# A change to a kernel

A Trainium2 kernel in Tile for eight cores. Each change is traced through the code before it is run; then its result is given, and at the end why.

## The inputs

From the reference program:

~~~python
D_MODEL = 1024
BATCH = 1
SEQ = 512
DEPTH = 2
GRID_W = 64
CTX_LEN = 256
N_EVEN = (DEPTH + 1) // 2
N_ODD = DEPTH // 2
HEAD_DIM = 64
ATT_HEADS = D_MODEL // (2 * HEAD_DIM)
KV_HEADS = ATT_HEADS // 4
Q_DIM = ATT_HEADS * HEAD_DIM
KV_DIM = KV_HEADS * HEAD_DIM
ATT_COLS = Q_DIM + 2 * KV_DIM
WINDOW = 128
BLOCK = 128
SPAN = BLOCK + 2 * WINDOW
AXIS_DIM = HEAD_DIM // 2
ROPE_BASE = 10000.0
RWKV_N = 64
RWKV_HEADS = D_MODEL // (2 * RWKV_N)
RWKV_DIM = RWKV_HEADS * RWKV_N
DECAY_LORA = 64
ICLR_LORA = 64
GATE_LORA = 128
RWKV_COLS = 3 * RWKV_DIM + DECAY_LORA + ICLR_LORA + GATE_LORA
RWKV_SPLITS = [RWKV_DIM, 2 * RWKV_DIM, 3 * RWKV_DIM,
               3 * RWKV_DIM + DECAY_LORA, 3 * RWKV_DIM + DECAY_LORA + ICLR_LORA]
IN_COLS = ATT_COLS + RWKV_COLS
FOURIER_GROUPS = 4
D_FF = 4 * D_MODEL
N_MOD = 6
NORM_EPS = 1e-6
GN_EPS = 64e-5
NEG_INF = -1e30
kernel_name = "hybrid_swa_rwkv7_fnet_dit"
~~~

The reference program's inputs, by name, type and shape, before any split over the cores:

~~~text
x: bfloat16 [1, 512, 1024]
c: bfloat16 [1, 1024]
ctx: bfloat16 [1, 256, 1024]
c_ctx: bfloat16 [1024]
ada_w: bfloat16 [2, 1024, 6144]
ada_b: bfloat16 [2, 6144]
norm1_g: bfloat16 [2, 1024]
norm2_g: bfloat16 [2, 1024]
mix_w_in: bfloat16 [1, 1024, 2560]
mix_w_out: bfloat16 [1, 1024, 1024]
attn_sink: bfloat16 [1, 8]
shift_mu_prev: bfloat16 [1, 1792]
shift_mu_next: bfloat16 [1, 1792]
decay_w0: bfloat16 [1, 2, 512]
decay_w2: bfloat16 [1, 2, 64, 512]
iclr_a0: bfloat16 [1, 2, 512]
iclr_a2: bfloat16 [1, 2, 64, 512]
gate_g2: bfloat16 [1, 128, 512]
key_kk: bfloat16 [1, 512]
key_ka: bfloat16 [1, 512]
bonus_rk: bfloat16 [1, 8, 64]
lnx_g: bfloat16 [1, 512]
lnx_b: bfloat16 [1, 512]
fourier_w_out: bfloat16 [1, 1024, 1024]
mlp_w1: bfloat16 [2, 1024, 4096]
mlp_w2: bfloat16 [2, 4096, 1024]
final_g: bfloat16 [1024]
~~~

## The kernel

This version passes the check below. Parts that the changes do not touch are left out, as marked.

~~~python
import math
from contextlib import ExitStack
import numpy as np
import ml_dtypes
import concourse.bass as bass
import concourse.tile as tile
from concourse import mybir
from concourse.kernels.custom_comms.mesh import (
    tile_mesh_allgather_device,
    tile_mesh_alltoall_device,
)
BF = mybir.dt.bfloat16
F32 = mybir.dt.float32
ALU = mybir.AluOpType
AF = mybir.ActivationFunctionType
AX = mybir.AxisListType
ALL = ("core_a", "core_b", "hbm")
G8 = [list(range(8))]
NEG = -1.0e30
def input_shard_spec():
    return {
        "c": (None, ALL),
        "c_ctx": (ALL,),
        "ada_w": (None, ALL, None),
        "attn_sink": (None, ALL),
        "decay_w0": (None, None, ALL),
        "decay_w2": (None, None, None, ALL),
        "iclr_a0": (None, None, ALL),
        "iclr_a2": (None, None, None, ALL),
        "gate_g2": (None, None, ALL),
        "key_kk": (None, ALL),
        "key_ka": (None, ALL),
        "bonus_rk": (None, ALL, None),
        "lnx_g": (None, ALL),
        "lnx_b": (None, ALL),
        "fourier_w_out": (None, None, ALL),
        "mlp_w1": (None, None, ALL),
        "mlp_w2": (None, ALL, None),
    }
def _consts():
    i = np.arange(128)
    eye = np.eye(128)
    same = (i[:, None] // 64) == (i[None, :] // 64)
    cols = {}
    cols["ident"] = eye
    sel = np.zeros((128, 34))
    for h in range(2):
        base = h * 17
        pick = [0, 1, 2, 7, 8, 9, 3 + h, 5 + h, 10 + h, 12 + h, 18, 19, 20, 21, 22, 14 + h, 16 + h]
        for j, r in enumerate(pick):
            sel[r, base + j] = 1.0
    cols["sel"] = sel
    cols["ones"] = np.ones((128, 128))
    cols["_a"] = np.zeros((128, 0))
    fold = lambda m: m[:, 0:64] + m[:, 64:128]
    cols["negi4"] = np.tile(fold(-eye), (1, 4))
    cols["blk1"] = same * 1.0
    rot = np.zeros((128, 128))
    for m in range(128):
        if m % 32 < 16:
            rot[m + 16, m] = -1.0
        else:
            rot[m - 16, m] = 1.0
    cols["rot"] = rot
    sh = np.zeros((128, 64))
    sh[64 + np.arange(64), np.arange(64)] = 1.0
    cols["shift"] = sh
    mi = i % 64
    lev = []
    for b in range(6):
# ... lines 71 to 73 left out
        fwd = blk & (t2[:, None] == 1) & (t2[None, :] == 0)
        lev.append(np.concatenate([fold(-(fwd * 1.0) - eye), fold(-(fwd.T * 1.0) - eye)], axis=1))
    cols["lev"] = np.concatenate(lev, axis=1)
    s, t = i[:, None], i[None, :]
    gm = []
    for d in range(2):
        strict = same & ((s < t) if d == 0 else (s > t))
        incl = same & ((s <= t) if d == 0 else (s >= t))
        gm.append(np.concatenate([fold(strict * 1.0), fold(incl * 1.0)], axis=1))
    cols["gm"] = np.concatenate(gm, axis=1)
    cols["mge"] = np.where(s >= t, 0.0, NEG)
    cols["mle"] = np.where(s <= t, 0.0, NEG)
    off, parts, o = {}, [], 0
    for k, v in cols.items():
        off[k] = (o, o + v.shape[1])
        o += v.shape[1]
        parts.append(v)
    cb = np.concatenate(parts, axis=1).astype(ml_dtypes.bfloat16)
    half = (i >= 64).astype(np.float64)
    al = -math.exp(-0.5)
    f = np.zeros((128, 8))
    f[:, 0] = np.where(half == 0, al, -al)
    f[:, 1] = -f[:, 0]
    f[:, 2] = al
    f[:, 4] = 1e-6
    f[:, 5] = 1e-12
    f[:, 6] = 64e-5
    f[:, 7] = 0.0
    tt = np.arange(512)
    inv = 10000.0 ** (-np.arange(0, 32, 2, dtype=np.float64) / 32)
    ang = np.zeros((128, 512))
    for m in range(128):
        pos = (tt // 64) if (m % 64) < 32 else (tt % 64)
        ang[m] = pos * inv[m % 16]
    cf = np.concatenate([f, np.cos(ang), np.sin(ang)], axis=1).astype(np.float32)
    a512 = 2 * np.pi * ((tt[:, None] * tt[None, :]) % 512) / 512
    hh, rr, jj = np.meshgrid(np.arange(2), np.arange(8), np.arange(32), indexing="ij")
    perm = (64 * rr + 32 * hh + jj).reshape(-1)
    ct = (np.stack([np.cos(a512), -np.sin(a512)]) / math.sqrt(512))[:, perm][:, :, perm]
    c2 = np.arange(256)
    a256 = 2 * np.pi * ((c2[:, None] * c2[None, :]) % 256) / 256
    cc = np.stack([np.cos(a256), np.sin(a256)]) / 16.0
    return cb, off, cf, ct.astype(ml_dtypes.bfloat16), cc.astype(ml_dtypes.bfloat16)
def bc(ap, n):
    return ap.unsqueeze(len(ap.shape)).to_broadcast([*ap.shape, n])
def bcm(ap, n):
    a = ap.unsqueeze(1)
    return a.to_broadcast([ap.shape[0], n, *ap.shape[1:]])
def kernel(tc: tile.TileContext, ins: dict, outs: list) -> None:
    nc = tc.nc
    pid = nc.partition_id()
    cb_np, off, cf_np, ct_np, cc_np = _consts()
    cb_d = nc.inline_tensor(cb_np, name="cb_c")
    cf_d = nc.inline_tensor(cf_np, name="cf_c")
    ct_d = nc.inline_tensor(ct_np, name="ct_c")
    cc_d = nc.inline_tensor(cc_np, name="cc_c")
    with (
        tc.psum_pool(name="psp", bufs=8) as psp,
        nc.allow_low_precision(reason="bf16 operands"),
        nc.allow_non_contiguous_dma(reason="column loads"),
        ExitStack() as top,
    ):
        _body(tc, nc, ins, outs, pid, off, cb_d, cf_d, ct_d, cc_d, psp, top)
def _body(tc, nc, ins, outs, pid, off, cb_d, cf_d, ct_d, cc_d, psp, top):
    v, s, g, pe = nc.vector, nc.scalar, nc.gpsimd, nc.tensor
    def pool(st, name):
        return st.enter_context(tc.sbuf_pool(name=name, bufs=1, reuse_waits="tile"))
    poolP = pool(top, "P")
    stM, stZ = ExitStack(), ExitStack()
# ... lines 143 to 145 left out
    def T(name, shape, dt=F32, tag=None, bufs=None):
        if tag:
            return cur[0].tile(shape, dt, name=name, tag=tag, bufs=bufs)
        return cur[0].tile(shape, dt, name=name)
    def TP(name, shape, dt=F32):
        return poolP.tile(shape, dt, name=name)
    def TM(name, shape, dt=F32, tag=None, bufs=None):
        if tag:
            return poolM.tile(shape, dt, name=name, tag=tag, bufs=bufs)
        return poolM.tile(shape, dt, name=name)
    def poolZ_tile(name, shape, dt=F32):
        return poolZ.tile(shape, dt, name=name)
    def F7(name):
        return poolM.tile([128, 768], F32, name=name, tag="f7", bufs=5)
    def PS(shape, dt=F32):
        return psp.tile(shape, dt, name="ps", tag="ps", bufs=5)
    def PA(shape, dt=F32):
        return psp.tile(shape, dt, name="pa", tag="pa", bufs=3)
    def mm(out, lhsT, rhs, start=True, stop=True):
        return pe.matmul(out, lhsT, rhs, start=start, stop=stop, skip_group_check=True)
    sy = nc.sync
    streams = iter(range(100))
    cT = poolZ_tile("cT", [128, 2], BF)
    xin = poolZ_tile("xin", [128, 6, 1024], BF)
    W = poolZ_tile("W", [128, 8, 384], BF)
    WA = TM("WA", [128, 8, 128], BF)
    WG = TM("WG", [128, 8, 128], BF)
# ... lines 173 to 176 left out
    sy.dma_start(out=aw[0][:], in_=ins["ada_w"][0][:, 0:2048])
    sy.dma_start(out=cT[:, 0:1], in_=ins["c"][0].unsqueeze(1))
    sy.dma_start(out=cT[:, 1:2], in_=ins["c_ctx"][:].unsqueeze(1))
    for P in range(6):
        if P == 2:
            CB = T("CB", list(cb_d.shape), BF)
            na = off["_a"][1]
            sy.dma_start(out=CB[:, 0:na], in_=cb_d[:, 0:na])
        src = ins["ctx"][0, P * 128 : (P + 1) * 128, :] if P < 2 else ins["x"][0, (P - 2) * 128 : (P - 1) * 128, :]
        sy.dma_start(out=xin[:, P], in_=src)
    def cst(name):
        a, b = off[name]
        return CB[:, a:b]
    ident, ones, blk1 = cst("ident"), cst("ones"), cst("blk1")
    wsrc = ins["mix_w_in"][0].rearrange("(k p) c -> p k c", p=128)
    grow = poolZ_tile("grow", [16, 128], BF)
# ... lines 193 to 196 left out
    mp, mn = ins["shift_mu_prev"][0], ins["shift_mu_next"][0]
    r_ = 0
    for src in (mp, mn):
        sy.dma_start(out=rows[r_ : r_ + 3, :], in_=src[0:1536].rearrange("(s h) -> s h", s=3)[:, bass.ds(pid * 64, 64)])
        sy.dma_start(out=rows[r_ + 3 : r_ + 7, :], in_=src[1536:1792].rearrange("(s h) -> s h", s=4))
        r_ += 7
    sy.dma_start(out=W[:, :, 128:256], in_=wsrc[:, :, 2304:2432])
    sy.dma_start(out=rows[14:16, :], in_=ins["decay_w0"][0])
# ... lines 205 to 215 left out
    CF = T("CF", list(cf_d.shape), F32)
    sy.dma_start(out=CF[:, 0:8], in_=cf_d[:, 0:8])
    fA, fN, fS, _, _, eps12, epsg = (CF[:, j : j + 1] for j in range(7))
    COS, SIN = CF[:, 8:520], CF[:, 520:1032]
    NV = 17
    wo = T("wo", [128, 8, 1024], BF)
    fw = T("fw", [128, 8, 128], BF)
    CC = T("CC", [128, 2, 2, 256], BF)
    w1, w2 = [None, None], [None, None]
    def load_mlp(l):
        w1[l] = T(f"w1_{l}", [128, 8, 512], BF)
        w2[l] = T(f"w2_{l}", [128, 4, 1024], BF)
        s1 = ins["mlp_w1"][l].rearrange("(k p) f -> p k f", p=128)
        s2_ = ins["mlp_w2"][l].rearrange("(f p) d -> p f d", p=128)
        for h in range(2):
            sy.dma_start(out=w1[l][:, 4 * h : 4 * h + 4], in_=s1[:, 4 * h : 4 * h + 4])
        for h in range(2):
            sy.dma_start(out=w2[l][:, 2 * h : 2 * h + 2], in_=s2_[:, 2 * h : 2 * h + 2])
    warm = TP("warm", [128, 1])
    v.memset(warm[:], 1.0)
# ... lines 236 to 251 left out
    m0g = poolZ_tile("m0g", [128, 8, 32])
    tile_mesh_allgather_device(tc, m0g[:], m0s[:], "R p f -> S p R f", replica_groups=G8, stream=next(streams))
    pv = PA([128, 112], BF)
    pe.transpose(pv[:, 0:16], grow[:], ident[0:16, 0:16])
    pe.transpose(pv[:, 16:112], abrow[:], ident[0:96, 0:96])
    gv = T("gv", [128, 40])
    ab = T("ab", [128, 96])
    msq = poolZ_tile("msq", [128, 8])
    ri = poolZ_tile("ri", [128, 6])
    def sumsq(P, c0_, c1_, j, act):
        if act:
            s.activation(sq[:, c0_:c1_], xin[:, P, c0_:c1_], AF.Square, scale=1.0 / 32, accum_out=msq[:, j : j + 1])
        else:
            v.tensor_tensor_reduce(sq2[:, c0_:c1_], xin[:, P, c0_:c1_], xin[:, P, c0_:c1_], 1.0 / 1024, 0.0, ALU.mult, ALU.add, msq[:, j : j + 1])
    pts = [(PS if k < 5 else PA)([128, 6, 128], BF) for k in range(8)]
    for pp in range(3):
        P0, P1 = 2 * pp, 2 * pp + 1
        sumsq(P0, 0, 1024, P0, pp == 2)
        if pp < 2:
            sumsq(P1, 0, 1024, P1, True)
        else:
            sumsq(P1, 0, 640, P1, True)
            sumsq(P1, 640, 1024, 6, False)
            v.tensor_tensor(msq[:, 5:6], msq[:, 5:6], msq[:, 6:7], op=ALU.add)
        s.activation(ri[:, P0 : P1 + 1], msq[:, P0 : P1 + 1], AF.Sqrt, bias=epsn)
        v.reciprocal(ri[:, P0 : P1 + 1], ri[:, P0 : P1 + 1])
        for P in (P0, P1):
            v.tensor_scalar(xin[:, P], xin[:, P], ri[:, P : P + 1], None, op0=ALU.mult)
            for k in range(8):
                pe.transpose(pts[k][:, P, :], xin[:, P, k * 128 : (k + 1) * 128], ident)
    s.copy(gv[:, 0:16], pv[:, 0:16])
    s.copy(ab[:], pv[:, 16:112])
# ... lines 284 to 291 left out
    xo = TM("xo", [64, 1024], BF)
# ... lines 293 to 306 left out
        src = ins["mix_w_out"][0][512 * h : 512 * h + 512, :].rearrange("(r j) n -> j r n", j=64)
# ... lines 308 to 324 left out
    if True:
# ... lines 326 to 330 left out
        GT = TM("GT", [128, 12, 128], BF)
        g.memset(GT[:], 0.0)
        QA = TM("QA", [128, 512], BF)
        KA = TM("KA", [128, 769], BF)
# ... lines 335 to 338 left out
        RT = TM("RT", [128, 2, 4, 128], BF)
        g.memset(RT[:], 0.0)
        SS = TM("SS", [128, 12, 64], BF)
# ... lines 342 to 359 left out
    def zmm(c, lo, hi):
        ps = PS([128, hi - lo])
        for k in range(8):
            mm(ps[:], (WA[:, k] if c == 0 else WG[:, k] if c == 640 else W[:, k, c - 128 : c]), hT[:, k, lo:hi], start=k == 0, stop=k == 7)
        return ps
    CTX = ((0, 256), (256, 768))
# ... lines 366 to 372 left out
        hp = slice(0, 64) if i == 3 else slice(64, 128)
# ... lines 374 to 377 left out
    def raw(c, lo, hi, o):
        ps = zmm(c, lo, hi)
        s.copy(o[:, lo:hi], ps[:])
    def shift_pe(zb, lo, hi, i):
        n = hi - lo
        ps = PS([128, n])
        mm(ps[:], dg[:, i], zb[:, lo:hi], stop=False)
        mm(ps[:, 1:n], dg[:, i + 1], zb[:, lo : hi - 1], start=False, stop=False)
        mm(ps[:, 0 : n - 1], dg[:, i + 2], zb[:, lo + 1 : hi], start=False, stop=True)
        return ps
# ... lines 388 to 391 left out
    ps = [zmm(256, lo, hi) for lo, hi in CTX]
# ... lines 393 to 395 left out
        ps = shift_pe(zlb, lo, hi, 0)
# ... lines 397 to 399 left out
    ps = zmm(128, 0, 256)
# ... lines 401 to 403 left out
        ps = PA([128, hi - lo])
# ... lines 405 to 408 left out
        ps = (PS if lo else PA)([128, hi - lo])
# ... lines 410 to 413 left out
        ps = zmm(128, 256, 768)
# ... lines 415 to 417 left out
    D = TM("D", [128, 12, 66])
# ... lines 419 to 428 left out
    eR = poolM.tile([128, 512], F32, name="eR", tag="f7", bufs=5)
# ... lines 430 to 432 left out
    for ps, lo, hi in pss_:
        s.activation(sa[:, lo:hi], ps[:], AF.Tanh, bias=vch[:, 0:1], scale=0.5)
    s.activation(c64(eI[:]), D[:, :, 1:65], AF.Exp, scale=fN)
    KR = TM("KR", [128, 6, 256], BF)
# ... lines 437 to 441 left out
    ps = PA([128, 6])
# ... lines 443 to 449 left out
    def uid(P, d):
        return d * 6 + P
    EP = [slice(0, 64), slice(64, 128)]
    gmc = cst("gm").rearrange("p (d a n) -> p d a n", d=2, a=2)
    MN = TM("MN", [128, 2, 6, 64], BF)
    MR = TM("MR", [128, 2, 4, 64], BF)
# ... lines 456 to 461 left out
    def gram(out, lhs, roff, d, p0, mask, PX, u0):
        n = 6 - p0
        ps = PX([128, n, 64])
        for P in range(p0, 6):
            for e in range(2):
                o_ = roff + 64 * e
                mm(ps[EP[e], P - p0], lhs[EP[d], P * 128 + 64 * e : P * 128 + 64 * e + 64], KR[EP[d], P, o_ : o_ + 64])
        v.tensor_tensor(out[:, u0 : u0 + n], ps[:], mask, op=ALU.mult)
# ... lines 470 to 488 left out
    def shift_v():
        for lo, hi in CTX:
            s.copy(zvb[:, lo:hi], shift_pe(zVb, lo, hi, 9)[:])
    def shift_r():
        ps = shift_pe(zRb, 256, 768, 6)
        v.tensor_tensor(KR[:, 2:6, 128:256], p2(ps[:]), p2(eR[:]), op=ALU.mult)
        v.scalar_tensor_tensor(rk[hi_], ps[hi_], vc[hi_, 12:13], k2[hi_, 256:768], op0=ALU.mult, op1=ALU.mult)
    def shift_g():
        s.activation(sgt[:], shift_pe(zGb, 256, 768, 12)[:], AF.Tanh, scale=0.5)
    def after(i, f):
        with tc.issue_after(i.ins):
            f()
# ... lines 501 to 511 left out
    GD = [(0, 0, 0, 0), (0, 0, 1, 1), (1, 1, 1, 1)]
# ... lines 513 to 563 left out
    def rotary():
        pr = PA([128, 512])
        mm(pr[:], cst("rot"), zA[:, 256:768])
        t1 = poolM.tile([128, 512], F32, name="t1", tag="f7", bufs=5)
        t2 = poolM.tile([128, 512], F32, name="t2", tag="f7", bufs=5)
        g.tensor_tensor(t1[:], zA[:, 256:768], COS, op=ALU.mult)
        v.tensor_tensor(t2[:], pr[:], SIN, op=ALU.mult)
        v.tensor_tensor(qk[:], t1[:], t2[:], op=ALU.add)
    def keys():
        ps = PA([64, 256])
        mm(ps[:], cst("shift"), zA[:, 0:256])
        s.copy(KA[lo_, 0:256], ps[:])
        ps = PA([64, 512])
        mm(ps[:], cst("shift"), qk[:])
        s.copy(KA[lo_, 256:768], ps[:])
# ... lines 579 to 581 left out
        ps = PA([128, 384])
# ... lines 583 to 589 left out
        ps = PA([128, 256])
        mm(ps[:], q, KA[lo_, 0:256])
        v.tensor_reduce(mx[:, b, 1:2], ps[:], axis=AX.X, op=ALU.max)
    def max_rows():
        mxx = T("mxx", [128, 4])
        v.tensor_tensor(mxx[:], mx[:, :, 0], mx[:, :, 1], op=ALU.max)
        v.tensor_scalar(ngm[:], mxx[:], sk8[:], -1.0, op0=ALU.max, op1=ALU.mult)
        pr = PA([128, 512])
        for b in range(4):
            mm(pr[64:65, b * 128 : (b + 1) * 128], ngm[:, b : b + 1], ident)
        s.copy(QA[64:65, :], pr[64:65, :])
# ... lines 601 to 617 left out
        ps = PA([1, 512])
        mm(ps[:], KA[0:97, 768:769], QA[0:97, :])
        s.activation(psk[0:1, :], ps[:], AF.Exp, scale=0.125)
    def weighted():
        po = PA([128, 4, 65])
        for b in range(4):
            qs = slice(b * 128, (b + 1) * 128)
            for j in range(2):
                mm(po[:, b], pcx[:, j, qs], Vt[:, j, 0, :], start=j == 0, stop=False)
            mm(po[:, b, 64:65], psk[0:1, qs], ones[0:1, 0:1], start=False, stop=False)
            kbs = [kb for kb in (b - 1, b, b + 1) if 0 <= kb < 4]
            for kb in kbs:
                o_ = (b - max(kb - 1, 0)) * 128
                mm(po[:, b], pl[:, kb, o_ : o_ + 128], Vt[:, 2 + kb, 0, :], start=False, stop=kb == kbs[-1])
        return po
# ... lines 633 to 638 left out
    Gr = T("Gr", [128, 8, 2, 64], BF)
    def transposed(src, each):
        for h in range(3):
            ps = PA([128, 2, 128], BF)
            for q in range(2):
                pe.transpose(ps[:, q, :], src(2 * h + q), ident)
            each(h, ps)
    def rh_evac(h, ps):
        dst = RHu[:].rearrange("p (d a) n -> p d a n", d=2)[:, :, 2 * h : 2 * h + 2, 0:64]
        s.copy(dst, ps[:].rearrange("p q (d n) -> p d q n", d=2))
    def bn_evac(h, ps):
        for q in range(2):
            s.activation(Bn[:, 2 * h + q], ps[:, q], AF.Identity, scale=nn2[:, 2 * h + q : 2 * h + q + 1])
    m1s = [TP("m1sa", [128, 32]), TP("m1sb", [128, 48])]
    m1g = [TP("m1ga", [128, 8, 32]), TP("m1gb", [128, 8, 48])]
    def m1_part(i):
        m1 = PA([128, 16])
        for j in range(16):
            mm(m1[:, j : j + 1], aw[i + 1][:, j * 128 : (j + 1) * 128], sil[:, 0:1])
        o = m1s[0][:, 16 * i : 16 * i + 16] if i < 2 else m1s[1][:, 16 * i - 32 : 16 * i - 16]
        s.copy(o, m1[:])
    def m1_gather(i):
        tile_mesh_allgather_device(tc, m1g[i][:], m1s[i][:], "R p f -> S p R f", replica_groups=G8, stream=next(streams))
    def readout_grams():
        for d in range(2):
            gram(Gr[:, :, 0], Bc, 128, d, 2, MR[:, d], PA, 4 * d)
        for d in range(2):
            gram(Gr[:, :, 1], Kd, 128, d, 2, bcm(gmc[:, d, 1], 4), PA, 4 * d)
# ... lines 667 to 674 left out
        py = PA([128, 4, 64])
# ... lines 676 to 716 left out
    transposed(lambda P: Bc[:, P * 128 : (P + 1) * 128], bn_evac)
    transposed(lambda P: Kd[:, P * 128 : (P + 1) * 128], lambda h, ps: s.copy(Kt[:, 2 * h : 2 * h + 2], ps[:]))
    unit = [(P, d) for d in range(2) for P in range(6)]
    for gi in range(3):
        ps = PA([128, 4, 64])
        for j in range(4):
            u = 4 * gi + j
            for ep in EP:
                mm(ps[ep, j], Ak[ep, u], Vt[ep, unit[u][0], 1, 0:64])
        s.copy(RHu[:, 4 * gi : 4 * gi + 4, 64:128], ps[:])
    l_ = level_t(4)
    max_rows()
# ... lines 729 to 733 left out
    WU = T("WU", [128, 12, 128], BF)
    for gi in range(3):
        ps = PS([128, 4, 128])
        for j in range(4):
            for ep in EP:
                mm(ps[ep, j], Ttc[gi][ep, j], RHu[ep, 4 * gi + j])
        (v.tensor_copy if gi == 1 else s.copy)(WU[:, 4 * gi : 4 * gi + 4], ps[:])
    Hs = poolM.tile([128, 12, 64], F32, name="Hs", tag="f7", bufs=5)
    slotR = [1, 0, 5, 4, 3, 2]
    for e in range(2):
        ep = slice(64 * e, 64 * e + 64)
        i64 = ident[ep, ep]
        for d in range(2):
            dp = slice(64 * d, 64 * d + 64)
            par = e if d == 0 else 1 - e
            pg = PS([128, 6, 64])
            ph = PS([128, 6, 64])
            for P in range(6):
                j, u = (P if d == 0 else slotR[P]), uid(P, d)
                mm(pg[dp, j], WU[ep, u, 0:64], Bn[ep, P, dp], stop=False)
                mm(pg[dp, j], i64, i64, start=False, stop=True)
                mm(ph[dp, j], Bn[ep, P, dp], WU[ep, u, 64:128], stop=False)
                mm(ph[dp, j], Kt[ep, P, dp], Vt[ep, P, 1, 0:64], start=False, stop=True)
            s.copy(GT[dp].rearrange("p (a b) n -> p a b n", b=2)[:, :, par, 64 * d : 64 * d + 64], pg[dp])
            edv = ed[dp].rearrange("p (a b) -> p a b", b=2)[:, :, par]
            v.tensor_tensor(Hs[dp].rearrange("p (a b) n -> p a b n", b=2)[:, :, par, :], ph[dp], bc(edv, 64), op=ALU.mult)
    v.tensor_copy(SS[:, 1], Hs[:, 0])
    for i in range(1, 11):
        ps = PS([128, 64])
        mm(ps[:], GT[:, i], SS[:, i])
        v.scalar_tensor_tensor(SS[:, i + 1], ps[:], ed[:, i : i + 1], Hs[:, i], op0=ALU.mult, op1=ALU.add)
    py = readout_first()
    pb2 = PA([128, 512])
# ... lines 767 to 771 left out
    Gs = T("Gs", [128, 512])
    s.activation(Gs[hi_], pg2[hi_], AF.Identity, scale=vc[hi_, 13:14])
    Bs = T("Bs", [128, 512])
    v.scalar_tensor_tensor(Bs[hi_], bo[hi_], vc[hi_, 14:15], pg2[hi_], op0=ALU.add, op1=ALU.mult)
    scores()
    pv = PA([128, 24], BF)
    pe.transpose(pv[:], grow2[:], ident[0:24, 0:24])
    v.tensor_copy(gv[:, 16:40], pv[:])
    md = TP("md", [128, 80])
    def md_part(i):
        a_, n_ = (0, 32) if i == 0 else (32, 48)
        v.tensor_reduce(md[:, a_ : a_ + n_], m1g[i][:].rearrange("p r f -> p f r"), axis=AX.X, op=ALU.add)
        v.tensor_tensor(md[:, a_ : a_ + n_], md[:, a_ : a_ + n_], ab[:, 16 + a_ : 16 + a_ + n_], op=ALU.add)
    def sc_part(nm, a, gq):
        t_ = TP(nm, [128, 8])
        v.scalar_tensor_tensor(t_[:], md[:, a : a + 8], 1.0, gv[:, gq : gq + 8], op0=ALU.add, op1=ALU.mult)
        return t_[:]
    gt1 = [md[:, 0:8], md[:, 48:56]]
    sh2 = [md[:, 8:16], md[:, 56:64]]
    gt2 = [md[:, 24:32], md[:, 72:80]]
    sh11 = md[:, 32:40]
    def mult8(nm, a_, b_):
        o = TP(nm, [128, 8])
        v.tensor_tensor(o[:], a_, b_, op=ALU.mult)
        return o[:]
    one = TP("one", [1, 1])
    v.memset(one[:], 1.0)
    gfin = gv[:, 32:40]
    shb = TP("shb", [128, 3, 8], BF)
    md_part(0)
    s20 = sc_part("s20", 16, 16)
    gs = [mult8("gs0", gt1[0], s20)]
    v.tensor_copy(shb[:, 0], sh2[0])
    def shift_bias(l):
        ps = PA([128, 4])
        for f in range(4):
            for k in range(8):
                mm(ps[:, f : f + 1], w1[l][:, k, f * 128 : (f + 1) * 128], shb[:, l, k : k + 1], start=k == 0, stop=k == 7)
        o = TP(f"sb{l}", [128, 4])
        v.tensor_copy(o[:], ps[:])
        return o
    for P in range(2, 6):
        for e in range(2):
            j = 2 * (P - 2) + e
            es = slice(64 * e, 64 * e + 64)
            mm(py[es, P - 2], RT[:, 0, P - 2, es], SS[:, 4 + j], start=False, stop=False)
            last_py = mm(py[es, P - 2], RT[:, 1, P - 2, es], SS[:, 11 - j], start=False, stop=True)
    cat = T("cat", [128, 512], BF)
    with tc.issue_after(last_py.ins):
        po = weighted()
    bst = T("bst", [128, 4, 6])
    mv = T("mv", [128, 4, 2])
    for P in range(4):
        v.bn_stats(bst[:, P], py[:, P])
    s.activation(warm[:], bst[:, 0, 0:1], AF.Sqrt, scale=0.0, bias=epsn)
    for P in range(4):
        v.bn_aggr(mv[:, P], bst[:, P])
    sd = T("sd", [128, 4])
    s.activation(sd[:], mv[:, :, 1], AF.Sqrt, bias=epsg)
    v.reciprocal(sd[:], sd[:])
    nmd = T("nmd", [128, 4])
    v.scalar_tensor_tensor(nmd[:], mv[:, :, 0], -1.0, sd[:], op0=ALU.mult, op1=ALU.mult)
    yts = [T("yta", [128, 2, 64], BF), T("ytb", [128, 2, 64], BF)]
    for P in range(4):
        if P % 2:
            s.activation(yts[1][:, P // 2], py[:, P], AF.Identity, scale=sd[:, P : P + 1], bias=nmd[:, P : P + 1])
        else:
            last_yt = v.tensor_scalar(yts[0][:, P // 2], py[:, P], mv[:, P, 0:1], sd[:, P : P + 1], op0=ALU.subtract, op1=ALU.mult)
    pty = PS([128, 512], BF)
    for P in range(4):
        last_gn = pe.transpose(pty[hi_, P * 128 : (P + 1) * 128], yts[P % 2][:, P // 2], ident)
    with tc.issue_after(last_yt.ins):
        rz = T("rz", [128, 4])
        v.reciprocal(rz[:], po[:, :, 64])
        ao = T("ao", [128, 4, 64], BF)
        v.tensor_tensor(ao[:], po[:, :, 0:64], bc(rz[:], 64), op=ALU.mult)
        pto = PA([64, 512], BF)
        for b in range(4):
            pe.transpose(pto[:, b * 128 : (b + 1) * 128], ao[:, b], ident)
        s.copy(cat[lo_], pto[:])
    yg = T("yg", [128, 512])
    v.tensor_tensor(yg[hi_], pty[hi_], Gs[hi_], op=ALU.mult)
    v.tensor_tensor(cat[hi_], yg[hi_], Bs[hi_], op=ALU.add)
    rec = TP("rec", [128, 8, 64], BF)
    tile_mesh_alltoall_device(tc, rec[:], cat[:].rearrange("p (r t) -> p r t", r=8), replica_groups=G8, stream=next(streams))
    xT = TP("xT", [128, 512])
    pt = PA([128, 8, 64], BF)
    for k in range(8):
        pe.transpose(pt[:, k, :], xo[:, k * 128 : (k + 1) * 128], ident[0:64, 0:64])
    s.copy(xT[:], pt[:].rearrange("p k t -> p (k t)"))
    with tc.issue_after(last_gn.ins):
        sb0 = shift_bias(0)
    WCS = TP("WCS", [128, 8, 256], BF)
    def fourier_weights():
        for q in range(4):
            for m in range(2):
                ps = PA([128, 2, 128])
                for w in range(2):
                    for kk_ in range(2):
                        mm(ps[:, w], CC[:, w, kk_, m * 128 : (m + 1) * 128], fw[:, 2 * q + kk_, :], start=kk_ == 0, stop=kk_ == 1)
                s.copy(WCS[:, 2 * q + m, :], ps[:].rearrange("p a b -> p (a b)"))
    with tc.issue_after(last_gn.ins):
        for i in (2, 3, 4):
            m1_part(i)
    m1_gather(1)
    stS.close()
    stM.close()
    cur[0] = pool(top, "Q")
    CT = T("CT", [128, 2, 4, 512], BF)
    sy.dma_start(out=CT[:], in_=ct_d[:, :, :].rearrange("w (k p) n -> p w k n", p=128))
    load_mlp(1)
    def k3(ap):
        return ap.rearrange("p (k t) -> p k t", k=8)
    def halves(ap):
        return [k3(ap)[:, :, 32 * h : 32 * h + 32] for h in range(2)]
    def rsqrt(x_, nm):
        q_ = T(nm + "q", [128, 8, 32], BF, "q_", 2)
        s.activation(q_[:], x_, AF.Square)
        ps = PA([128, 32])
        for k in range(8):
            mm(ps[:], onesd[:], q_[:, k], start=k == 0, stop=k == 7)
        r_ = T(nm + "r", [128, 32])
        s.activation(r_[:], ps[:], AF.Sqrt, bias=epsn)
        v.reciprocal(r_[:], r_[:])
        return r_
    last_st0 = [None]
    def stage(i, h, y, x_, sx=None, kmajor=False):
        nm = f"st{i}{h}"
        hs = T(nm + "h", [128, 8, 32], BF if i < 3 else F32, "hs" if i < 3 else "hsf", 2)
        xo = T(nm + "x", [128, 8, 32], F32, "xo", 4)
        if i == 0:
            t1_ = T(nm + "a", [128, 8, 32], F32, "ta", 2)
            v.tensor_tensor(t1_[:], y, bc(gs[0], 32), op=ALU.mult)
            v.tensor_tensor(hs[:], t1_[:], sx, op=ALU.add)
            t2_ = T(nm + "b", [128, 8, 32], F32, "tb", 2)
            v.tensor_tensor(t2_[:], y, bc(gt1[0], 32), op=ALU.mult)
            last_st0[0] = v.tensor_tensor(xo[:], t2_[:], x_, op=ALU.add)
        else:
            v.tensor_tensor(xo[:], y, x_, op=ALU.add)
            v.tensor_tensor(hs[:], xo[:], bc(scales[i], 32), op=ALU.mult)
        if i < 3:
            hg = T(nm + "g", [128, 8, 8, 32], BF, "hg", 4)
            if kmajor:
                tile_mesh_allgather_device(tc, hg[:], hs[:], "R p k t -> S p k R t", replica_groups=G8, stream=next(streams))
            else:
                tile_mesh_allgather_device(tc, hg[:].rearrange("p r k t -> p r (k t)"), hs[:].rearrange("p k t -> p (k t)"), "R p f -> S p R f", replica_groups=G8, stream=next(streams))
        r_ = rsqrt(xo[:], nm)
        if i == 3:
            return hs, r_
        rg = T(nm + "rg", [128, 256], F32, "rg", 4)
        tile_mesh_allgather_device(tc, rg[:].rearrange("p (r t) -> p r t", r=8), r_[:], "R p f -> S p R f", replica_groups=G8, stream=next(streams))
        return hg, rg, xo
    last_w2 = [None]
    def mlp_half(l, h, hg, rg, sb):
        nm = f"ml{l}{h}"
        hid = T(nm + "hid", [128, 4, 256], BF, "hid", 2)
        for fp in range(2):
            ps = PS([128, 2, 256])
            for a_ in range(2):
                f = 2 * fp + a_
                for k in range(8):
                    mm(ps[:, a_], w1[l][:, k, f * 128 : (f + 1) * 128], hg[:, :, k, :], start=k == 0, stop=k == 7)
            nr = T(f"{nm}nr{fp}", [128, 2, 256], F32, "nr", 2)
            v.tensor_tensor(nr[:], ps[:], bcm(rg[:], 2), op=ALU.mult)
            rl = T(f"{nm}rl{fp}", [128, 2, 256], F32, "rl", 2)
            for a_ in range(2):
                f = 2 * fp + a_
                s.activation(rl[:, a_], nr[:, a_], AF.Relu, bias=sb[:, f : f + 1])
            v.tensor_tensor(hid[:, 2 * fp : 2 * fp + 2], rl[:], rl[:], op=ALU.mult)
        snd = T(nm + "snd", [128, 8, 8, 32], BF, "snd", 2)
        pss = [PS([128, 2, 256]) for _ in range(4)]
        for fp in range(2):
            for d in range(8):
                for f in (2 * fp, 2 * fp + 1):
                    last_w2[0] = mm(pss[d // 2][:, d % 2], w2[l][:, f, d * 128 : (d + 1) * 128], hid[:, f], start=f == 0 and d % 2 == 0, stop=f == 3)
        gate = gt2[l]
        for k in range(8):
            src = pss[k // 2][:, k % 2].rearrange("p (r t) -> p r t", r=8)
            if k % 2:
                s.activation(snd[:, :, k, :], src, AF.Identity, scale=gate[:, k : k + 1])
            else:
                v.tensor_scalar(snd[:, :, k, :], src, gate[:, k : k + 1], None, op0=ALU.mult)
        rcv = T(nm + "rcv", [128, 8, 256], BF, "rcv", 2)
        tile_mesh_alltoall_device(tc, rcv[:], snd[:].rearrange("p r k t -> p r (k t)"), replica_groups=G8, stream=next(streams))
        return rcv
    def total(rcv):
        ps = PA([128, 8, 32])
        for r in range(8):
            mm(ps[:].rearrange("p a b -> p (a b)"), ident, rcv[:, r], start=r == 0, stop=r == 7)
        return ps[:]
    sx0 = T("sx0", [128, 512])
    v.tensor_tensor(k3(sx0[:]), k3(xT[:]), bc(s20, 64), op=ALU.mult)
    ps = PS([128, 512])
    for d in range(8):
        for r in range(8):
            last_wo = mm(ps[:, d * 64 : (d + 1) * 64], wo[:, r, d * 128 : (d + 1) * 128], rec[:, r], start=r == 0, stop=r == 7)
    with tc.issue_after(last_wo.ins):
        fourier_weights()
    st0 = [stage(0, h, halves(ps[:])[h], halves(xT[:])[h], halves(sx0[:])[h]) for h in range(2)]
    with tc.issue_after(last_st0[0].ins):
        md_part(1)
        s21 = sc_part("s21", 64, 24)
        s11 = sc_part("s11", 40, 8)
        gown = TP("gown", [128, 1])
        v.tensor_copy(gown[:], md[:, bass.ds(48 + pid, 1)])
        v.tensor_copy(shb[:, 1], sh2[1])
        v.tensor_copy(shb[:, 2], sh11)
    scales = [s20, s11, s21, gfin]
    m0_ = [mlp_half(0, h, st0[h][0], st0[h][1], sb0) for h in range(2)]
    with tc.issue_after(last_w2[0].ins):
        sb1 = shift_bias(1)
        ps = PA([128, 1])
        for k in range(8):
            mm(ps[:], WCS[:, k, 0:128], shb[:, 2, k : k + 1], start=k == 0, stop=k == 7)
        ysh = T("ysh", [128, 1])
        v.tensor_scalar(ysh[:], ps[:], math.sqrt(512.0), gown[:], op0=ALU.mult, op1=ALU.mult)
    st1 = [stage(1, h, total(m0_[h]), st0[h][2][:], kmajor=True) for h in range(2)]
    U = T("U", [128, 4, 256], BF)
    for h in range(2):
        hg, rg = st1[h][0], st1[h][1]
        hk = hg[:].rearrange("p k r t -> p k (r t)")
        pc_ = PA([128, 2])
        for j in range(2):
            mm(pc_[:, j : j + 1], rg[0:1, 128 * j : 128 * j + 128], one[:])
        rc = T(f"rc{h}", [128, 2])
        v.tensor_copy(rc[:], pc_[:])
        ps = PS([128, 2, 256])
        for j in range(2):
            for k in range(8):
                mm(ps[:, j], hk[:, k, 128 * j : 128 * j + 128], WCS[:, k, :], start=k == 0, stop=k == 7)
            s.activation(U[:, 2 * h + j], ps[:, j], AF.Identity, scale=rc[:, j : j + 1])
    st2 = []
    frs = []
    for h in range(2):
        ps = PS([128, 256])
        for t in range(4):
            for w in range(2):
                mm(ps[:], U[:, t, w * 128 : (w + 1) * 128], CT[:, w, t, 256 * h : 256 * h + 256], start=t == 0 and w == 0, stop=t == 3 and w == 1)
        fy = T(f"fy{h}", [128, 8, 32], BF)
        s.activation(fy[:].rearrange("p r t -> p (r t)"), ps[:], AF.Identity, scale=gown[:])
        if h == 0:
            s.activation(fy[:, 0, 0:1], ps[:, 0:1], AF.Identity, scale=gown[:], bias=ysh[:])
        fr = T(f"fr{h}", [128, 8, 32], BF)
        tile_mesh_alltoall_device(tc, fr[:], fy[:], replica_groups=G8, stream=next(streams))
        frs.append(fr)
    st2 = [stage(2, h, frs[h][:], st1[h][2][:]) for h in range(2)]
    m1_ = [mlp_half(1, h, st2[h][0], st2[h][1], sb1) for h in range(2)]
    for h in range(2):
        o_, r_ = stage(3, h, total(m1_[h]), st2[h][2][:])
        ob = T(f"ob{h}", [128, 8, 32], BF)
        v.tensor_tensor(ob[:], o_[:], bcm(r_[:], 8), op=ALU.mult)
        pt = PA([128, 2, 128], BF)
        for k in range(8):
            hp = slice(32 * (k // 2), 32 * (k // 2) + 32)
            pe.transpose(pt[hp, k % 2, :], ob[:, k], ident)
        ot = T(f"ot{h}", [128, 256], BF)
        s.copy(ot[:], pt[:].rearrange("p a b -> p (a b)"))
        og = T(f"og{h}", [128, 8, 256], BF)
        tile_mesh_allgather_device(tc, og[:], ot[:], "R p f -> S p R f", replica_groups=G8, stream=next(streams))
        for q in range(4):
            dst = outs[0][0].rearrange("(r z t) (q f) -> z q t r f", t=32, z=2, q=4)[h, q]
            (nc.sync if q % 2 else nc.scalar).dma_start(out=dst, in_=og[32 * q : 32 * q + 32])
~~~

## The check

Each version is built for the chip and then run in the instruction-level simulator with its race detector on. The run must end, and the outputs must be finite and agree with the reference within bounds. A version can fail by a data race, a semaphore race, a deadlock, NaN or inf, wrong values, a read of memory that it has not written, or a refusal by the build. The simulator fills memory that was never written with NaN and refuses most reads of bytes that still belong to an earlier tile. Tile gives a tile its slot at its first write; tiles of one tag take their slots in the order in which the code first writes them, while other ready work may be reordered; a deadlock over slots is found when the kernel is built. The race detector takes semaphore waits and drains, with what follows from them, as order. Queue order serves between TensorE's matmuls and transposes, except in the row-tile case below; on another engine it does not order a compute instruction's write after an earlier compute instruction's read, whatever the distance. It also counts as data races, when nothing orders them, two engines on one PSUM bank and 32-partition quadrant, reads included; two matmuls from different row tiles of one tiling mode into one bank and quadrant; and two Pool instructions in which different Q7 cores both read or both write the same 16 partitions, the cores being counted from each operand's start partition. A wait on an engine's compute instruction covers its earlier compute instructions. Most reads of SBUF or PSUM bytes last written under another tensor's name are refused, padding included.

## Change 1, to the kernel above

~~~diff
--- before.py
+++ after.py
@@ -17,6 +17,7 @@
 ALL = ("core_a", "core_b", "hbm")
 G8 = [list(range(8))]
 NEG = -1.0e30
+PIECES = ((0, 16), (16, 32), (48, 16))
 def input_shard_spec():
     return {
         "c": (None, ALL),
@@ -107,8 +108,7 @@
         ang[m] = pos * inv[m % 16]
     cf = np.concatenate([f, np.cos(ang), np.sin(ang)], axis=1).astype(np.float32)
     a512 = 2 * np.pi * ((tt[:, None] * tt[None, :]) % 512) / 512
-    hh, rr, jj = np.meshgrid(np.arange(2), np.arange(8), np.arange(32), indexing="ij")
-    perm = (64 * rr + 32 * hh + jj).reshape(-1)
+    perm = np.concatenate([(64 * np.arange(8)[:, None] + o + np.arange(n)[None, :]).reshape(-1) for o, n in PIECES])
     ct = (np.stack([np.cos(a512), -np.sin(a512)]) / math.sqrt(512))[:, perm][:, :, perm]
     c2 = np.arange(256)
     a256 = 2 * np.pi * ((c2[:, None] * c2[None, :]) % 256) / 256
@@ -882,80 +882,87 @@
     load_mlp(1)
     def k3(ap):
         return ap.rearrange("p (k t) -> p k t", k=8)
-    def halves(ap):
-        return [k3(ap)[:, :, 32 * h : 32 * h + 32] for h in range(2)]
-    def rsqrt(x_, nm):
-        q_ = T(nm + "q", [128, 8, 32], BF, "q_", 2)
+    def rsqrt(x_, nm, n):
+        q_ = T(nm + "q", [128, 8, n], BF)
         s.activation(q_[:], x_, AF.Square)
-        ps = PA([128, 32])
+        ps = PA([128, n])
         for k in range(8):
             mm(ps[:], onesd[:], q_[:, k], start=k == 0, stop=k == 7)
-        r_ = T(nm + "r", [128, 32])
+        r_ = T(nm + "r", [128, n])
         s.activation(r_[:], ps[:], AF.Sqrt, bias=epsn)
         v.reciprocal(r_[:], r_[:])
         return r_
-    last_st0 = [None]
-    def stage(i, h, y, x_, sx=None, kmajor=False):
-        nm = f"st{i}{h}"
-        hs = T(nm + "h", [128, 8, 32], BF if i < 3 else F32, "hs" if i < 3 else "hsf", 2)
-        xo = T(nm + "x", [128, 8, 32], F32, "xo", 4)
-        if i == 0:
-            t1_ = T(nm + "a", [128, 8, 32], F32, "ta", 2)
-            v.tensor_tensor(t1_[:], y, bc(gs[0], 32), op=ALU.mult)
-            v.tensor_tensor(hs[:], t1_[:], sx, op=ALU.add)
-            t2_ = T(nm + "b", [128, 8, 32], F32, "tb", 2)
-            v.tensor_tensor(t2_[:], y, bc(gt1[0], 32), op=ALU.mult)
-            last_st0[0] = v.tensor_tensor(xo[:], t2_[:], x_, op=ALU.add)
+    def gather_h(nm, hs, n, kmajor=False):
+        if kmajor:
+            hg = T(nm, [128, 8, 8, n], BF)
+            tile_mesh_allgather_device(tc, hg[:], hs, "R p k t -> S p k R t", replica_groups=G8, stream=next(streams))
         else:
-            v.tensor_tensor(xo[:], y, x_, op=ALU.add)
-            v.tensor_tensor(hs[:], xo[:], bc(scales[i], 32), op=ALU.mult)
-        if i < 3:
-            hg = T(nm + "g", [128, 8, 8, 32], BF, "hg", 4)
-            if kmajor:
-                tile_mesh_allgather_device(tc, hg[:], hs[:], "R p k t -> S p k R t", replica_groups=G8, stream=next(streams))
-            else:
-                tile_mesh_allgather_device(tc, hg[:].rearrange("p r k t -> p r (k t)"), hs[:].rearrange("p k t -> p (k t)"), "R p f -> S p R f", replica_groups=G8, stream=next(streams))
-        r_ = rsqrt(xo[:], nm)
-        if i == 3:
-            return hs, r_
-        rg = T(nm + "rg", [128, 256], F32, "rg", 4)
-        tile_mesh_allgather_device(tc, rg[:].rearrange("p (r t) -> p r t", r=8), r_[:], "R p f -> S p R f", replica_groups=G8, stream=next(streams))
-        return hg, rg, xo
-    last_w2 = [None]
-    def mlp_half(l, h, hg, rg, sb):
+            hg = T(nm, [128, 8, 8, n], BF)
+            tile_mesh_allgather_device(tc, hg[:].rearrange("p r k t -> p r (k t)"), hs.rearrange("p k t -> p (k t)"), "R p f -> S p R f", replica_groups=G8, stream=next(streams))
+        return hg
+    def gather_r(nm, r_, n):
+        rg = T(nm, [128, 8, n])
+        tile_mesh_allgather_device(tc, rg[:], r_, "R p f -> S p R f", replica_groups=G8, stream=next(streams))
+        return rg
+    def pc(ap, h):
+        o, n = PIECES[h]
+        return ap[:, :, o : o + n]
+    def w1_part(l, h, hg, rgp, sb):
+        n = PIECES[h][1]
+        N = 8 * n
+        A = 512 // N
         nm = f"ml{l}{h}"
-        hid = T(nm + "hid", [128, 4, 256], BF, "hid", 2)
-        for fp in range(2):
-            ps = PS([128, 2, 256])
-            for a_ in range(2):
-                f = 2 * fp + a_
+        hid = T(nm + "hid", [128, 4, N], BF, f"hid{h}", 1)
+        for fp in range(4 // A):
+            ps = PS([128, A, N])
+            for a_ in range(A):
+                f = A * fp + a_
                 for k in range(8):
-                    mm(ps[:, a_], w1[l][:, k, f * 128 : (f + 1) * 128], hg[:, :, k, :], start=k == 0, stop=k == 7)
-            nr = T(f"{nm}nr{fp}", [128, 2, 256], F32, "nr", 2)
-            v.tensor_tensor(nr[:], ps[:], bcm(rg[:], 2), op=ALU.mult)
-            rl = T(f"{nm}rl{fp}", [128, 2, 256], F32, "rl", 2)
-            for a_ in range(2):
-                f = 2 * fp + a_
+                    last = mm(ps[:, a_], w1[l][:, k, f * 128 : (f + 1) * 128], hg[:, :, k, :], start=k == 0, stop=k == 7)
+            nr = T(f"{nm}nr{fp}", [128, A, N], F32, "nr", 2)
+            v.tensor_tensor(nr[:].rearrange("p a (r t) -> p a r t", r=8), ps[:].rearrange("p a (r t) -> p a r t", r=8), bcm(rgp, A), op=ALU.mult)
+            rl = T(f"{nm}rl{fp}", [128, A, N], F32, "rl", 2)
+            for a_ in range(A):
+                f = A * fp + a_
                 s.activation(rl[:, a_], nr[:, a_], AF.Relu, bias=sb[:, f : f + 1])
-            v.tensor_tensor(hid[:, 2 * fp : 2 * fp + 2], rl[:], rl[:], op=ALU.mult)
-        snd = T(nm + "snd", [128, 8, 8, 32], BF, "snd", 2)
-        pss = [PS([128, 2, 256]) for _ in range(4)]
+            v.tensor_tensor(hid[:, A * fp : A * fp + A], rl[:], rl[:], op=ALU.mult)
+        return hid, last
+    def w2_part(l, h, hid):
+        n = PIECES[h][1]
+        N = 8 * n
+        A = 512 // N
+        nm = f"ml{l}{h}"
+        snd = T(nm + "snd", [128, 8, 8, n], BF, f"snd{h}", 1)
+        pss = [PS([128, A, N]) for _ in range(8 // A)]
         for fp in range(2):
             for d in range(8):
                 for f in (2 * fp, 2 * fp + 1):
-                    last_w2[0] = mm(pss[d // 2][:, d % 2], w2[l][:, f, d * 128 : (d + 1) * 128], hid[:, f], start=f == 0 and d % 2 == 0, stop=f == 3)
+                    last = mm(pss[d // A][:, d % A], w2[l][:, f, d * 128 : (d + 1) * 128], hid[:, f], start=f == 0 and d % A == 0, stop=f == 3)
         gate = gt2[l]
-        for k in range(8):
-            src = pss[k // 2][:, k % 2].rearrange("p (r t) -> p r t", r=8)
-            if k % 2:
-                s.activation(snd[:, :, k, :], src, AF.Identity, scale=gate[:, k : k + 1])
+        for q in range(8 // A):
+            src = pss[q][:].rearrange("p a (r t) -> p a r t", r=8)
+            if q % 2 == 0:
+                dst = snd[:].rearrange("p r k t -> p k r t")[:, A * q : A * q + A]
+                v.tensor_tensor(dst, src, gate[:, A * q : A * q + A].unsqueeze(2).unsqueeze(3).to_broadcast([128, A, 8, n]), op=ALU.mult)
             else:
-                v.tensor_scalar(snd[:, :, k, :], src, gate[:, k : k + 1], None, op0=ALU.mult)
-        rcv = T(nm + "rcv", [128, 8, 256], BF, "rcv", 2)
+                for a_ in range(A):
+                    k = A * q + a_
+                    s.activation(snd[:, :, k, :], src[:, a_], AF.Identity, scale=gate[:, k : k + 1])
+        rcv = T(nm + "rcv", [128, 8, N], BF)
         tile_mesh_alltoall_device(tc, rcv[:], snd[:].rearrange("p r k t -> p r (k t)"), replica_groups=G8, stream=next(streams))
-        return rcv
-    def total(rcv):
-        ps = PA([128, 8, 32])
+        return rcv, last
+    def mlp(l, hgs, rgs, sb):
+        hid = [None] * 3
+        rcv = [None] * 3
+        hid[0], _ = w1_part(l, 0, hgs[0], rgs[0], sb)
+        hid[1], _ = w1_part(l, 1, hgs[1], rgs[1], sb)
+        rcv[0], _ = w2_part(l, 0, hid[0])
+        hid[2], _ = w1_part(l, 2, hgs[2], rgs[2], sb)
+        rcv[1], _ = w2_part(l, 1, hid[1])
+        rcv[2], last = w2_part(l, 2, hid[2])
+        return rcv, last
+    def total(rcv, n):
+        ps = PA([128, 8, n])
         for r in range(8):
             mm(ps[:].rearrange("p a b -> p (a b)"), ident, rcv[:, r], start=r == 0, stop=r == 7)
         return ps[:]
@@ -967,8 +974,20 @@
             last_wo = mm(ps[:, d * 64 : (d + 1) * 64], wo[:, r, d * 128 : (d + 1) * 128], rec[:, r], start=r == 0, stop=r == 7)
     with tc.issue_after(last_wo.ins):
         fourier_weights()
-    st0 = [stage(0, h, halves(ps[:])[h], halves(xT[:])[h], halves(sx0[:])[h]) for h in range(2)]
-    with tc.issue_after(last_st0[0].ins):
+    y0 = k3(ps[:])
+    hg0 = []
+    for h, (o, n) in enumerate(PIECES):
+        t1_ = T(f"st0{h}a", [128, 8, n])
+        v.tensor_tensor(t1_[:], pc(y0, h), bc(gs[0], n), op=ALU.mult)
+        hs = T(f"st0{h}h", [128, 8, n], BF)
+        v.tensor_tensor(hs[:], t1_[:], pc(k3(sx0[:]), h), op=ALU.add)
+        hg0.append(gather_h(f"hg0{h}", hs[:], n))
+    t2_ = T("st0b", [128, 8, 64])
+    v.tensor_tensor(t2_[:], y0, bc(gt1[0], 64), op=ALU.mult)
+    x0 = T("x0", [128, 8, 64])
+    last_x0 = v.tensor_tensor(x0[:], t2_[:], k3(xT[:]), op=ALU.add)
+    rg0 = gather_r("rg0", rsqrt(x0[:], "st0", 64)[:], 64)
+    with tc.issue_after(last_x0.ins):
         md_part(1)
         s21 = sc_part("s21", 64, 24)
         s11 = sc_part("s11", 40, 8)
@@ -976,58 +995,85 @@
         v.tensor_copy(gown[:], md[:, bass.ds(48 + pid, 1)])
         v.tensor_copy(shb[:, 1], sh2[1])
         v.tensor_copy(shb[:, 2], sh11)
-    scales = [s20, s11, s21, gfin]
-    m0_ = [mlp_half(0, h, st0[h][0], st0[h][1], sb0) for h in range(2)]
-    with tc.issue_after(last_w2[0].ins):
+    rcv, last_w2 = mlp(0, hg0, [pc(rg0[:], h) for h in range(3)], sb0)
+    with tc.issue_after(last_w2.ins):
         sb1 = shift_bias(1)
         ps = PA([128, 1])
         for k in range(8):
             mm(ps[:], WCS[:, k, 0:128], shb[:, 2, k : k + 1], start=k == 0, stop=k == 7)
         ysh = T("ysh", [128, 1])
         v.tensor_scalar(ysh[:], ps[:], math.sqrt(512.0), gown[:], op0=ALU.mult, op1=ALU.mult)
-    st1 = [stage(1, h, total(m0_[h]), st0[h][2][:], kmajor=True) for h in range(2)]
+    x1 = T("x1", [128, 8, 64])
     U = T("U", [128, 4, 256], BF)
-    for h in range(2):
-        hg, rg = st1[h][0], st1[h][1]
+    CS = T("CS", [128, 4])
+    ut = 0
+    for h, (o, n) in enumerate(PIECES):
+        v.tensor_tensor(pc(x1[:], h), total(rcv[h], n), pc(x0[:], h), op=ALU.add)
+        hs = T(f"st1{h}h", [128, 8, n], BF)
+        v.tensor_tensor(hs[:], pc(x1[:], h), bc(s11, n), op=ALU.mult)
+        hg = gather_h(f"hg1{h}", hs[:], n, True)
+        rgp = gather_r(f"rg1{h}", rsqrt(pc(x1[:], h), f"st1{h}", n)[:], n)
         hk = hg[:].rearrange("p k r t -> p k (r t)")
-        pc_ = PA([128, 2])
-        for j in range(2):
-            mm(pc_[:, j : j + 1], rg[0:1, 128 * j : 128 * j + 128], one[:])
-        rc = T(f"rc{h}", [128, 2])
-        v.tensor_copy(rc[:], pc_[:])
-        ps = PS([128, 2, 256])
-        for j in range(2):
+        rk_ = rgp[:].rearrange("p r t -> p (r t)")
+        for j in range(n // 16):
+            ps = PS([128, 256])
             for k in range(8):
-                mm(ps[:, j], hk[:, k, 128 * j : 128 * j + 128], WCS[:, k, :], start=k == 0, stop=k == 7)
-            s.activation(U[:, 2 * h + j], ps[:, j], AF.Identity, scale=rc[:, j : j + 1])
-    st2 = []
+                last_u = mm(ps[:], hk[:, k, 128 * j : 128 * j + 128], WCS[:, k, :], start=k == 0, stop=k == 7)
+            pc_ = PA([128, 1])
+            with tc.issue_after(last_u.ins):
+                mm(pc_[:], rk_[0:1, 128 * j : 128 * j + 128], one[:])
+            v.tensor_copy(CS[:, ut : ut + 1], pc_[:])
+            s.activation(U[:, ut], ps[:], AF.Identity, scale=CS[:, ut : ut + 1])
+            ut += 1
+    fys = [T("fya", [128, 8, 16], BF), T("fyb", [128, 8, 48], BF)]
     frs = []
-    for h in range(2):
-        ps = PS([128, 256])
-        for t in range(4):
+    c_ = 0
+    for h, (o, n) in enumerate(PIECES):
+        N = 8 * n
+        ps = PS([128, N])
+        for t_ in range(4):
             for w in range(2):
-                mm(ps[:], U[:, t, w * 128 : (w + 1) * 128], CT[:, w, t, 256 * h : 256 * h + 256], start=t == 0 and w == 0, stop=t == 3 and w == 1)
-        fy = T(f"fy{h}", [128, 8, 32], BF)
-        s.activation(fy[:].rearrange("p r t -> p (r t)"), ps[:], AF.Identity, scale=gown[:])
+                mm(ps[:], U[:, t_, w * 128 : (w + 1) * 128], CT[:, w, t_, c_ : c_ + N], start=t_ == 0 and w == 0, stop=t_ == 3 and w == 1)
+        c_ += N
+        dst = fys[0][:] if h == 0 else fys[1][:, :, o - 16 : o - 16 + n]
+        s.activation(dst, ps[:].rearrange("p (r t) -> p r t", r=8), AF.Identity, scale=gown[:])
         if h == 0:
-            s.activation(fy[:, 0, 0:1], ps[:, 0:1], AF.Identity, scale=gown[:], bias=ysh[:])
-        fr = T(f"fr{h}", [128, 8, 32], BF)
-        tile_mesh_alltoall_device(tc, fr[:], fy[:], replica_groups=G8, stream=next(streams))
-        frs.append(fr)
-    st2 = [stage(2, h, frs[h][:], st1[h][2][:]) for h in range(2)]
-    m1_ = [mlp_half(1, h, st2[h][0], st2[h][1], sb1) for h in range(2)]
-    for h in range(2):
-        o_, r_ = stage(3, h, total(m1_[h]), st2[h][2][:])
-        ob = T(f"ob{h}", [128, 8, 32], BF)
-        v.tensor_tensor(ob[:], o_[:], bcm(r_[:], 8), op=ALU.mult)
-        pt = PA([128, 2, 128], BF)
-        for k in range(8):
-            hp = slice(32 * (k // 2), 32 * (k // 2) + 32)
-            pe.transpose(pt[hp, k % 2, :], ob[:, k], ident)
-        ot = T(f"ot{h}", [128, 256], BF)
-        s.copy(ot[:], pt[:].rearrange("p a b -> p (a b)"))
-        og = T(f"og{h}", [128, 8, 256], BF)
-        tile_mesh_allgather_device(tc, og[:], ot[:], "R p f -> S p R f", replica_groups=G8, stream=next(streams))
-        for q in range(4):
-            dst = outs[0][0].rearrange("(r z t) (q f) -> z q t r f", t=32, z=2, q=4)[h, q]
-            (nc.sync if q % 2 else nc.scalar).dma_start(out=dst, in_=og[32 * q : 32 * q + 32])
+            s.activation(fys[0][:, 0, 0:1], ps[:, 0:1], AF.Identity, scale=gown[:], bias=ysh[:])
+        if h != 1:
+            fr = T(f"fr{h}", [128, 8, 16 if h == 0 else 48], BF)
+            tile_mesh_alltoall_device(tc, fr[:], fys[h // 2][:], replica_groups=G8, stream=next(streams))
+            frs.append(fr)
+    x2 = T("x2", [128, 8, 64])
+    hg2 = []
+    for h, (o, n) in enumerate(PIECES):
+        if h == 0:
+            v.tensor_tensor(x2[:, :, 0:16], frs[0][:], x1[:, :, 0:16], op=ALU.add)
+        elif h == 1:
+            v.tensor_tensor(x2[:, :, 16:64], frs[1][:], x1[:, :, 16:64], op=ALU.add)
+        hs = T(f"st2{h}h", [128, 8, n], BF)
+        v.tensor_tensor(hs[:], pc(x2[:], h), bc(s21, n), op=ALU.mult)
+        hg2.append(gather_h(f"hg2{h}", hs[:], n))
+    rg2 = gather_r("rg2", rsqrt(x2[:], "st2", 64)[:], 64)
+    rcv, _ = mlp(1, hg2, [pc(rg2[:], h) for h in range(3)], sb1)
+    nd = 0
+    for h, (o, n) in enumerate(PIECES):
+        x3 = T(f"x3{h}", [128, 8, n])
+        v.tensor_tensor(x3[:], total(rcv[h], n), pc(x2[:], h), op=ALU.add)
+        r_ = rsqrt(x3[:], f"st3{h}", n)
+        hf = T(f"st3{h}h", [128, 8, n])
+        v.tensor_tensor(hf[:], x3[:], bc(gfin, n), op=ALU.mult)
+        ob = T(f"ob{h}", [128, 8, n], BF)
+        v.tensor_tensor(ob[:], hf[:], bcm(r_[:], 8), op=ALU.mult)
+        og = gather_h(f"og{h}", ob[:], n, True)
+        ogk = og[:].rearrange("p k r t -> p k (r t)")
+        nr_ = 128 // n
+        for c in range(n // 16):
+            ot = T(f"ot{h}{c}", [128, 1024], BF)
+            for e in range(2):
+                pt = PA([128, 4, 128], BF)
+                for k in range(4):
+                    pe.transpose(pt[:, k, :], ogk[:, 4 * e + k, 128 * c : 128 * c + 128], ident)
+                (s.copy if e else v.tensor_copy)(ot[:, 512 * e : 512 * e + 512], pt[:].rearrange("p k f -> p (k f)"))
+            dst = outs[0][0].rearrange("(r t) f -> r t f", t=64)[nr_ * c : nr_ * c + nr_, o : o + n, :]
+            (nc.sync if nd % 2 else nc.scalar).dma_start(out=dst, in_=ot[:].rearrange("(r t) f -> r t f", t=n))
+            nd += 1
~~~

### Trace

1. Hunks in order.
 - `PIECES = ((0, 16), (16, 32), (48, 16))` is new. `perm` in `_consts` is rebuilt from it and permutes rows and columns of CT.
 - `rsqrt`, `gather_h`, `gather_r`, `pc` replace `halves`, `rsqrt`, `stage`. Tiles lose the tags q_, hg, rg, xo.
 - `w1_part`, `w2_part`, `mlp` replace `mlp_half`. Tags hid0..2 and snd0..2 have one slot each; nr and rl have two; PS tiles are [128,A,N].
 - Stage 0 is inlined: three `hg0`, one x0, one `rg0`.
 - Stage 1 and U: per piece `total`, gathers, U[:, ut], and CS [128,4].
 - The Fourier output: `fys` of 16 and 48 tokens, two all-to-alls.
 - Stages 2 and 3: x2, the second `mlp`, `og` gathered k-major, transposes into `ot` [128,1024], four output DMAs.

2. Does the permutation fit the pieces? Piece 0 gives 64r+0..15 for r=0..7, 128 entries. Piece 1 gives 64r+16..47, 256 entries. Piece 2 gives 64r+48..63, 128 entries. The sum is 512. CT row blocks are thus 0 for piece 0, 1 and 2 for piece 1, 3 for piece 2. In the U loop `n // 16` is 1, 2, 1, so `ut` is 0; 1, 2; 3. `hk[:, k, 128*j : ...]` flattens (r t) with the same n. Column starts `c_` are 0, 128, 384. All agree, and token 0 stays at `fys[0][:, 0, 0:1]`, where `ysh` is added.

3. PSUM sizes. For n=16, N=128 and A=4; for n=32, N=256 and A=2. Both give A*N = 512 fp32, one bank. `w1_part` takes 1, 2, 1 PS tiles, `w2_part` 2, 4, 2. The most at once in a call is 4 of 5 slots.

4. Can the start flags of `w2_part` lose a partial sum? With A=4, d=0 f=0 starts and clears the bank's bits, then f=1 adds. d=1 f=0 has start False; its bits are clear, so it overwrites, and f=1 adds. The pass fp=1 has no start, so all add. d=4 starts the second tile. The Trainium skill's PSUM page gives exactly this idiom for disjoint columns, `first_mm` only on the bank's first matmul, and matmuls complete in program order. In `w1_part` each start clears bits of groups already finished, not data. Closed.

5. Can slots deadlock? PS first writes go: y0, w1(0), w1(1)x2, w2(0)x2, w1(2), w2(1)x4, w2(2)x2. Each tile's readers need only earlier tiles and gathers. Does w1(2) depend on something later? It needs hg0[2] and rg0, both created before `mlp`. In PA, `sb1` and `ysh` are written after `last_w2` and before `total(rcv[0])`; their inputs (w1[1], WCS, shb) do not need the totals. hid0 of layer 1 waits for w2(0) of layer 0, which runs earlier. snd0 of layer 1 waits for the earlier all-to-all. No cycle appears.

6. Operands. `v.tensor_tensor(nr..., ps..., bcm(rgp, A))`: rgp is [128,8,n], broadcast to [128,A,8,n], three free dims; one PSUM input. The gate product has dst strides n, 8n, 1, also three free dims, in a layout of three 3-D patterns; in0 is PSUM, gate is SBUF. `s.activation` with `src[:, a_]` is [128,8,n]. Vector reads even q, Scalar odd q: different banks. The matmul `rk_[0:1, ...]` against `one` is fp32 [1,128] by [1,1]. All legal by the skill's port rules.

7. Who writes what is read? x1 pieces cover 0..15, 16..47, 48..63. frs[1] is sent at h=2, after both writes into `fys[1]` (offsets 0..31 and 32..47), and its 48 tokens fill x2[:, :, 16:64] at h=1 before piece 2 reads 48..63. `h // 2` gives 0 and 1. x2 is complete before `rsqrt`. CS is written a column at a time, each before its U. s11 and s21 come from the block before `mlp`. `y0` keeps its tile after `ps` is rebound. No removed name (`stage`, `halves`, `scales`) is still used in printed lines.

8. Names. T without a tag takes name as its own slot. st00h, st10q, st30h, hg00, rg0, rg10, ot10 and ot11 are distinct.

9. Space: Q grows by about 7 KiB for ot, 8 for hg and og, 8 for rcv, 6 for stage tiles, 3 for q_, 2 for rg, some 35 KiB. Q comes to about 138 KiB, and the late-used persistent tiles printed (wo 16, w1_0 and w2_0 16, CF, CB, fw, CC, WCS, rec, xT) add around 55 KiB. That is below the 208 KiB, though the left-out declarations prevent a full total. A residual risk of H stays.

10. Streams: the later part rises from 20 to 25 collectives, and `range(100)` has room. What a stream costs in semaphores is not printed.

11. Output. og is [128, k, r, t]; `ogk[:, 4e+k, 128c : +128]` transposes to rows (r t), columns feature (4e+k)*128+p, landing at 512e+128k. For n=32, c=1 covers r=4..7; nr_=4, dst [4:8, 16:48]. For n=16, nr_=8. Rows and features agree. Each bank has four transposes that do not accumulate, bf16, even runs.

12. Is `ot[:].rearrange("(r t) f -> r t f", t=n)` a legal DMA source? Its second dim steps one partition. The Trainium skill's DMA page warns that a non-leading dim stepping whole partitions is mis-addressed by descriptor generation, with "(k p) f -> p k f" as its example. Here the order is kept: r steps n rows, t one row, 8*16 or 4*32 = 128, so the two dims collapse exactly into one dim of 128 partitions, unlike the transposed example. Whether the builder collapses them is not printed. If it does not, bytes past the row of `ot` would be read. This stays open and is the main doubt.

13. Weighing. Permutation, flags, slots and writes close. The riskiest new access is the `ot` source of step 12; its dims are contiguous over `(r t)`, so it names the 128 rows in order and can be expressed as one partition dim. Space is the second doubt. No certain fault was found, so the forecast is a pass with moderate confidence.

Verdict before the run: it passes the check (chance of passing: 66 in 100).

### Result

The version read memory that it had not written, or went out of bounds.

~~~text
concourse.bass_interp.WorkerFailure: Worker process crashed during simulation: 1 (exit code 1), 2 (exit code 1), 3 (exit code 1), 4 (exit code 1), 5 (exit code 1), 6 (exit code 1), 7 (exit code 1), 8 (exit code 1)
Worker 1 raised ValueError: ot00_3060: access pattern [[16384, 8], [1, 16384]] at element offset 0, with 2-byte elements, spans bytes [0, 32768) of each partition, counted from the tensor's first byte there, but the tensor's bytes there are [0, 2048). On trn2 a run past the end does not wrap into the next partition: it lands on whatever is allocated after the tensor in the same one. Keep the access inside the tensor, or allocate one tensor that covers the whole range
(The other workers' errors are in this exception's `raised`, and on stderr.)
~~~

## Trying a fix

Step 12 left this fault open. For `ot00`, h=0 and c=0, `t` and `f` merge into 16*1024 = 16384 elements in one partition: 32768 bytes against a row of 2048. The repair must slice partitions through dim 0, one `r` per DMA.

~~~diff
--- before.py
+++ after.py
@@ -1075,5 +1075,6 @@
                     pe.transpose(pt[:, k, :], ogk[:, 4 * e + k, 128 * c : 128 * c + 128], ident)
                 (s.copy if e else v.tensor_copy)(ot[:, 512 * e : 512 * e + 512], pt[:].rearrange("p k f -> p (k f)"))
-            dst = outs[0][0].rearrange("(r t) f -> r t f", t=64)[nr_ * c : nr_ * c + nr_, o : o + n, :]
-            (nc.sync if nd % 2 else nc.scalar).dma_start(out=dst, in_=ot[:].rearrange("(r t) f -> r t f", t=n))
-            nd += 1
+            for i in range(nr_):
+                dst = outs[0][0].rearrange("(r t) f -> r t f", t=64)[nr_ * c + i, o : o + n, :]
+                (nc.sync if nd % 2 else nc.scalar).dma_start(out=dst, in_=ot[n * i : n * i + n, :])
+                nd += 1
~~~

Each source is now `n` partitions by 1024 elements, inside the row of `ot`, and each destination is the matching [n, 1024] block. The 24 DMAs, 8+4+4+8, cover all 512 tokens once. No tile or PSUM bank is added, and the build already fitted. The remaining risk is a fault in the new pieces or collectives that the bounds error hid; the trace found none, so a pass is likelier. Chance of passing: 77 in 100.

The patched version passed the check.

The run confirms the access as the fault, with none hidden behind it; the patched version was not run on a chip. The patch cures it and keeps the change, but issues 24 output DMAs in place of four. "The repair must slice partitions through dim 0, one `r` per DMA" is half false: the rule asks only that dim 0 carry the partitions, and one DMA per `r` is the form that this patch takes. Whether `dma_start` accepts the undivided `ot[:]` against a destination split into `r` and `t` is not printed.

## Why change 1 failed

The rule that decides is in the message and on the Trainium skill's DMA page: an SBUF-side pattern takes its partition from dim 0 alone, and later dims run on inside that row. Before the change, `in_=og[32 * q : 32 * q + 32]` kept partitions in dim 0 and split tokens on the DRAM side. A chip would be harmed: by that page such patterns run on trn2 and read unrelated bytes, so wrong rows would be stored.

The trace in hindsight. Step 12 quoted the right line and the right warning, then leaned on "Here the order is kept", so that the two dims "collapse exactly into one dim of 128 partitions". No printed line performs that collapse. Writing out the steps for n = 16 would have shown that `t`, a non-leading dim, steps 1024 elements, a whole row of `ot`; the message shows it merged with `f`, not with `r`. Calling the skill's example "transposed" did not excuse this case: the page's rule covers any non-leading dim that steps whole partitions.

Step 13 named this source the riskiest new access, yet discounted the doubt because it "can be expressed as one partition dim"; the code did not express it so.

Step 9's total was an estimate over partly hidden declarations; the patched version, which leaves every allocation as it was, builds. Step 10's growth in streams is also carried by the patched version.

To carry over. When a change splits the partition dim of an SBUF tile in a DMA operand, write out the step and count of every dim; any non-leading dim stepping a whole row stays inside the partition that dim 0 names and overruns the tile, even where the rows are in order. By the page, a destination walked through a DGE shape register is exempt. Otherwise do the blocking with separate DMAs, as the patch does, or on the DRAM side.
